# A change to a kernel

A Trainium2 kernel in raw Bass. Each change is traced through the code before it is run; then its result is given, and at the end why.

## The inputs

From the reference program:

~~~python
D_MODEL = 1024
BATCH = 1
SEQ = 256
DEPTH = 2
GRID_W = 64
HEAD_DIM = 64
Q_BLOCK = 128
EPS = 1e-6
A_Q_HEADS = 8
A_KV_HEADS = 2
ROPE_THETA = 10000.0
B_HEADS = 4
B_HEAD_DIM = 128
B_CHUNK = 128
C_HEADS = 8
NA_ROWS = 8
NA_COLS = 16
D_HEADS = 4
D_QK_DIM = 64
D_V_DIM = 2 * D_QK_DIM
T5_BUCKETS = 32
T5_MAX_DIST = 128
MEM_LEN = 256
CA_HEADS = 4
CA_HEAD_DIM = 128
D_FF = 2816
CONV_W = 3
EV_SIZES = (A_Q_HEADS * HEAD_DIM, A_KV_HEADS * HEAD_DIM, A_KV_HEADS * HEAD_DIM,
            B_HEADS * B_HEAD_DIM, B_HEADS * B_HEAD_DIM, B_HEADS * B_HEAD_DIM, B_HEADS * B_HEAD_DIM,
            4 * B_HEADS)
OD_SIZES = (C_HEADS * HEAD_DIM, C_HEADS * HEAD_DIM, C_HEADS * HEAD_DIM,
            2 * D_HEADS * D_QK_DIM, 2 * D_HEADS * D_QK_DIM, D_HEADS * D_V_DIM)
EV_MIX = A_Q_HEADS * HEAD_DIM + B_HEADS * B_HEAD_DIM
OD_MIX = C_HEADS * HEAD_DIM + D_HEADS * D_V_DIM
N_FOX = 6
N_DSA = 5
N_SB = 5
N_IDX_HEADS = 8
IDX_DIM = 64
TOPK_MAX = 256
N_MEM = 256
N_CA_HEADS = 4
def setup_inputs(seed=0):
    out = dict(first_inputs(seed))
    for name, value in second_inputs(seed + 1).items():
        if name != "x":
            out[name + "_2"] = value
    return out
def setup_inputs(seed=0):
    import zlib
    import numpy as np
    out = dict(_drawn_inputs(seed))
    spreads = {}
    factors = {'norm_cross': 8.0,
     'norm_mem': 6.152,
     'ev_attn_qk_gain': 8.0,
     'ev_mlstm_gain': 3.753,
     'od_na_qk_gain': 8.0,
     'od_na_rpb': 3.813,
     'od_diff_qk_gain': 3.853,
     'od_diff_gain': 4.887,
     'ca_qk_gain': 6.947,
     'ffn1_norm_2': 4.981,
     'mix_norm_2': 3.435,
     'b_fgate_2': 57.36,
     'ca_norm_2': 8.0,
     'mem_norm_2': 8.0,
     'ffn2_norm_2': 6.281,
     'final_norm_2': 7.987}
    for name, (base, spread) in spreads.items():
        noise = np.random.default_rng([zlib.crc32(name.encode()), seed]).standard_normal(out[name].shape)
        drawn = base * np.exp(spread * noise) if base else spread * noise
        out[name] = jnp.asarray(drawn.astype(out[name].dtype))
    for name, factor in factors.items():
        out[name] = (out[name] * factor).astype(out[name].dtype)
    return out
~~~

## The kernel

This version passes the check below. Parts that the changes do not touch are left out, as marked.

~~~python
import math
from contextlib import ExitStack
import numpy as np
import concourse.bass as bass
from concourse import mybir
F32 = mybir.dt.float32
F32R = mybir.dt.float32r
I32 = mybir.dt.int32
ALU = mybir.AluOpType
ACT = mybir.ActivationFunctionType
AX_X = mybir.AxisListType.X
P = 128
SEQ = 256
QT = SEQ // P
D = 1024
KT = D // P
HD = 64
D_FF = 2816
FF_STEP = 256
FF_STEPS = D_FF // FF_STEP
FF_LAG = 2
GRID_W = 64
NEG = -1e30
# ... lines 24 to 29 stand in the diff
DEPTH = 2
LOG_EXP = "natural_log_exp_and_others"
HEAD_ROWS = 16
LAM_INIT = 0.8 - 0.6 * math.exp(-0.3 * 1)
TOPK = min(256, SEQ // 4)
def constant_columns():
# ... lines 36 to 43 left out
    before = np.concatenate([(k < q)[:, t, 0:(t + 1) * P] for t in range(QT)], axis=1)
# ... lines 45 to 49 left out
    c0 = np.clip(col - 8, 0, GRID_W - 16)
# ... lines 51 to 74 left out
    for d in (HD, P):
        rows = np.zeros((P, 64))
# ... lines 77 to 79 left out
    for n, scale in (("rows_even", np.where(p < 8, 1.0, eight)), ("rows_odd", np.where(p < 8, 1.0, eight)),
                     ("rows_cross", np.where(p < 4, 1.0, root)), ("rows_cell", root), ("rows_diff", root * (1.0 - LAM_INIT))):
# ... lines 82 to 100 left out
    at, early, where = 0, 0, {}
# ... lines 102 to 104 left out
        early = at if n in EARLY else early
    return where, at, early
def param_rows():
# ... lines 108 to 114 stand in the diff
    small = at
    rows["ffn_conv_w"] = 2 * P
    rows["ffn_conv_b"] = 2 * P + DEPTH * 3 * 44
    return rows, small, rows["ffn_conv_b"] + DEPTH * 44
def build(nc, io):
    ctx = ExitStack()
    with ctx:
# ... lines 122 to 126 left out
        prow, n_small, n_rows = param_rows()
        raw = [sb(f"raw{i}", [P, CHUNK]) for i in range(SLOTS)]
        whi = [sb(f"whi{i}", [P, CHUNK], F32R) for i in range(SETS)]
        wlo = [sb(f"wlo{i}", [P, CHUNK], F32R) for i in range(SETS)]
        xT = sb("xT", [P, KT, SEQ])
        X = [(sb(f"x{n}_hi", [P, KT, SEQ], F32R), sb(f"x{n}_lo", [P, KT, SEQ], F32R)) for n in range(2)]
        ft = sb("ft", [P, 23, SEQ])
        gt = sb("gt", [P, 24, SEQ])
        vt = sb("vt", [P, QT, D])
        wk = sb("wk", [P, 8, 512])
        con = sb("con", [P, n_const])
        cols = sb("cols", [P, 5 * P])
# ... lines 139 to 148 left out
        stat = sb("stat", [P, 4, 24])
        top8 = sb("top8", [P, QT, 8])
        rstd = wk[:, 6:8, :]
        rstd2 = wk[:, 4:6, :]
# ... lines 153 to 163 left out
        mem_out = (gt[:, 8:16, :], gt[:, 16:24, :])
        mem_x = gt[:, 16:24, :]
        mem_rs2, mem_rs = gt[:, 4, :], gt[:, 7, :]
        bank_pairs = [ctx.enter_context(nc.psum_tensor(f"banks{i}", [P, 2, 512], F32)) for i in range(4)]
        banks = [bank_pairs[i // 2][:, i % 2, :] for i in range(8)]
        lin_bank, post_bank = banks[4:6], banks[6:8]
        na_skew = nc.dram_tensor("na_skew", [56, 64, P], F32)
        t5_skew = nc.dram_tensor("t5_skew", [4, SEQ, 512], F32)
        mem_in = [nc.dram_tensor(f"mem_in{i}", [P, KT * SEQ], F32) for i in range(2 * DEPTH)]
        na_bias = gt[:, 0:16, :].rearrange("p (h t) k -> p h t k", t=QT)
# ... lines 174 to 179 stand in the diff
            return con[:, at + lo:at + (w if n is None else lo + n)]
        def C3(name):
            return C(name).rearrange("p (t k) -> p t k", t=QT)
# ... lines 183 to 189 stand in the diff
        pair_probs = [wk[:, i:i + 2, :] for i in (0, 6)]
        pair_probsT = wk[:, 4:6, :]
        TRI = 3 * P
        stick_tmp, stick_soft = ([ft[:, t:t + 3, :].rearrange("p a b -> p (a b)").rearrange("p (j c) -> p j c", c=TRI) for t in tiles]
                                 for tiles in ((9, 12), (0, 3)))
        index_tmp = [wk[:, i, 0:3 * P] for i in (6, 7)]
# ... lines 196 to 203 stand in the diff
                 "qk_spread", "qk_normed", "qk_rot", "qk_roped", "qk_rot_used", "gate_pre", "gate_ln", "gate_lf",
                 "gate_rows", "att_scores", "att_max", "att_exp", "att_prob", "att_pt", "att_pts", "att_o",
                 "att_done", "att_z", "rows_hi", "rows_ready", "idx_scores", "idx_relu", "idx_acc", "ffn_gate", "ffn_up", "ffn_conv0", "ffn_conv",
                 "ffn_tanh", "ffn_act", "ffn_down", "ffn_out", "angle_ready", "lam_dots", "lam_exp",
                 "mem_turned", "mem_copied", "mem_squared", "mem_summed", "mem_ss", "mem_rs", "mem_scale", "mem_scaled", "mem_stored")
        S = {n: sem(n) for n in names}
        stages, chunks, units_of = [], [], []
        on_pool = [False]
        n_of = {}
# ... lines 213 to 217 left out
        def chunk(n, pieces):
# ... lines 219 to 276 left out
        def stage(kind, join=False, fill=None, **f):
            stages.append(dict(kind=kind, join=join, fill=fill or {}, late=on_pool[0], **f))
# ... lines 279 to 284 left out
        def linear(units, norm=None, parts=None, then=None, **more):
# ... lines 286 to 290 left out
        def features(w, buf, c0, n, dst0, post="copy", scale=1.0, dst=ft):
# ... lines 292 to 297 left out
        def values(w, buf, c0, n, v0, post="token"):
# ... lines 299 to 314 left out
        def make_parts(src, n, buf, tile, made, per=1, by=None, scale=1.0):
# ... lines 316 to 319 left out
        def heads_norm(groups, d=None, rows=None, rope=None, gates=None, **more):
            row = 0
# ... lines 322 to 326 left out
        def attention(kind, units, **more):
# ... lines 328 to 342 left out
        def small_heads(buf, qtile, ktile, hs, v0, place, kv=None, bias=None, row=False, **more):
            heads = []
            for h in hs:
                pb, kh = (h % 2) * HD, h if kv is None else kv(h)
                heads.append(dict(q=ft[pb:pb + HD, qtile + h // 2, :], k=ft[pb:pb + HD, ktile + (h // 2 if kv is None else kh), :],
                                  pb=((place + h) % 2) * HD, d=HD, v=vt[:, :, v0 + kh * HD:v0 + (kh + 1) * HD],
                                  bias=None if bias is None else bias(h), row=h if row else None, half=slice(pb, pb + HD)))
# ... lines 350 to 424 left out
        def ffn(norm, then, w_up, w_down, scale, conv_layer):
            s0 = number("ffn", FF_STEPS)
            d0, o0 = number("down", FF_STEPS - 1), number("ffn_out", 4)
# ... lines 428 to 445 left out
            stage("ffn", join=True, steps=steps, s0=s0, d0=d0, o0=o0, scale=scale, conv=conv_layer, norm=norm, then=then, act=act,
                  gate=[lin_bank[(n_of["lin"] + j) % 2] for j in range(2)], last=[units_of[n_of["lin"] - 2 + j] for j in range(2)],
                  c0=number("conv", FF_STEPS) if conv_layer is not None else 0)
# ... lines 449 to 514 left out
        for l in range(DEPTH):
            b = nm["buf"]
            nm, now = fold(prow["mix_norm_2"] + 8 * l, b), nm
            ffn(now, nm, io["ffn1_w_gu_2"][l], io["ffn1_w_down_2"][l], 0.5, None)
            nm, now = fold(prow["ca_norm_2"] + 8 * l, 1 - b), nm
            first_of_hybrid = len(chunks) if l == 0 else first_of_hybrid
            before = hybrid_mixer(now, nm, l)
            nm, now = fold(prow["ffn2_norm_2"] + 8 * l, b), nm
            cross_attention_2(now, nm, DEPTH + l, before, io["ca_w_q_2"][l], io["ca_w_kv_2"][l], io["ca_w_o_2"][l])
# ... lines 524 to 531 stand in the diff
            st["bar"] = bars
        seen = [0] * SLOTS
        for i, c in enumerate(chunks):
            seen[i % SLOTS] += 16 * len(c["pieces"])
# ... lines 536 to 538 left out
        for st in stages:
            for slot in st["fill"].values():
                while reached < slot[0]:
                    chunks[units_of[reached]["chunk"]]["pool"] = st["kind"] in ("attention", "heads", "index") and st["late"]
                    reached += 1
            if st["kind"] == "linear":
                reached = st["units"][-1]["u"] + 1
        by_engine = {True: 0, False: 0}
        for c in chunks:
            c["pool"] = c["pool"] or c.get("on_pool", False)
# ... lines 549 to 554 stand in the diff
        def _(eng):
            def rows(name, src, signal="params_loaded"):
                at, n, done = prow[name], src.shape[0], 0
                while done < n:
                    t, p0 = divmod(at + done, P)
                    k = min(n - done, P - p0)
                    eng.dma_start(prm[p0:p0 + k, t, :], src[done:done + k, :]).then_inc(S[signal], 16)
                    n_param_dmas[0] += signal == "params_loaded"
                    done += k
            def load(i):
# ... lines 565 to 569 left out
                for dst, src in c["pieces"]:
                    eng.dma_start(dst, src).then_inc(loaded[i % SLOTS], 16)
            load(0)
            load(1)
            load(2)
# ... lines 575 to 581 stand in the diff
            for name in ("ev_attn_qk_gain", "od_na_qk_gain", "od_diff_qk_gain"):
                t, p0 = divmod(prow[name], P)
                for half in range(2):
                    eng.dma_start(prm[p0:p0 + 2, t, half * HD:(half + 1) * HD], io[name][0]).then_inc(S["params_loaded"], 16)
                    n_param_dmas[0] += 1
            rows("ffn_conv_w", io["ffn_conv_w"].rearrange("l j (r c) -> (l j r) c", c=P))
# ... lines 588 to 593 stand in the diff
                eng.dma_start(dst, src.partition_broadcast(P)).then_inc(S["vectors_loaded"], 16)
            eng.dma_start(t5_hot, io["t5_onehot"]).then_inc(S["first_vectors_loaded"], 16)
            eng.dma_start(t5_tab[:, :], io["t5_table"]).then_inc(S["first_vectors_loaded"], 16)
            eng.dma_start(lam_in, io["od_diff_lambda"][0].rearrange("a b -> (a b)").partition_broadcast(P)).then_inc(S["first_vectors_loaded"], 16)
            everywhere(gate_bias[:, 0:16], io["ev_gate_bias"][0])
            everywhere(gate_bias[:, 16:28], io["b_fgate_2"].rearrange("l h -> (l h)"))
            def spill(which):
                eng.wait_ge(S["mem_scale"], which + 1)
                for i in range(2):
                    done = (2 * which + i) * (KT + 1)
                    for k in range(KT):
# ... lines 605 to 611 stand in the diff
            for h in range(8):
                eng.dma_start(rpt[7 * h:7 * h + 7, 0:31], io["od_na_rpb"][0, h, 4:11, :]).then_inc(S["rpb_loaded"], 16)
            for h in range(4):
                eng.wait_ge(S["t5_rows_made"], h + 1)
                eng.dma_start(t5_skew.ap()[h].rearrange("(p n) c -> p n c", n=2), t5_rows[:, h, :].unsqueeze(1).to_broadcast([P, 2, 512]))\
                   .then_inc(S["t5_stored"], 16)
            spill(0)
            eng.wait_ge(S["rpb_loaded"], 8 * 16)
            eng.dma_start(na_skew.ap(), rpt.unsqueeze(1).to_broadcast([56, 64, P])).then_inc(S["na_stored"], 16)
            eng.wait_ge(S["na_stored"], 16)
            eng.wait_ge(S["t5_stored"], 16 * 4)
            eng.wait_ge(S["lam_dots"], 1)
            eng.wait_ge(S["mem_stored"], 16 * 2)
            for r in range(4):
                for h in range(8):
                    src = bass.AP(na_skew, (7 * h + 3 - r) * 64 * P + 15, [[P - 1, GRID_W], [64 * P, 4], [1, GRID_W]])
                    dst = na_bias[(r % 2) * 64:(r % 2) * 64 + 64, h, r // 2, :].rearrange("p (a c) -> p a c", c=GRID_W)
                    eng.dma_start(dst, src).then_inc(S["bias_loaded"], 16)
            for t in range(QT):
                src = bass.AP(t5_skew, t * P * 511, [[511, P], [SEQ * 512, 4], [1, SEQ]])
                eng.dma_start(t5_bias[:, :, t, :], src).then_inc(S["bias_loaded"], 16)
            def split(i):
                ch, full = chunks[i], raw[i % SLOTS]
# ... lines 635 to 648 stand in the diff
                    spill(1)
                if c["pool"]:
                    split(i)
        BIAS_DMAS = 34
        @block.tensor
        def _(eng):
            def enter(i, st):
                if i and not st["join"]:
                    eng.drain().then_inc(S["pe_stage"], 1)
# ... lines 658 to 660 left out
                    eng.wait_ge(S["act_stage"], st["bar"])
                    eng.wait_ge(S["dve_stage"], st["bar"])
# ... lines 663 to 731 left out
            def t5_row(h):
                eng.matmul(banks[(0, 3, 6, 0)[h]][:, :], t5_tab[:, h:h + 1].to_broadcast([32, P]), t5_hot, start=True, stop=True)\
                   .then_inc(S["t5_made"], 1)
# ... lines 735 to 743 left out
            def mem_turn(which):
                eng.wait_ge(S["mem_loaded"], 16 * (which + 1))
                if which == 0:
                    eng.wait_ge(S["t5_rows_made"], 3)
                    t5_row(3)
                    eng.wait_ge(S["cols_copied"], 1)
                for b in (1, 2, 3, 0):
                    if which == 0 and b == 0:
                        eng.wait_ge(S["t5_rows_made"], 4)
                    for k in range(2):
                        for t in range(QT):
                            at = k * SEQ + t * P
                            col = (2 * b + k) * P
                            m = eng.transpose(banks[b][:, at:at + P], mem_rows[:, t, col:col + P], ident)
                    m.then_inc(S["mem_turned"], 1)
            def mem_sums(which):
                eng.wait_ge(S["mem_summed"], which + 1)
                flat = mem_sq.rearrange("p k c -> p (k c)")
# ... lines 762 to 773 stand in the diff
                    u = un["u"]
                    if i == 0 and (nm is not None or parts is not None):
                        signal, at, per, tiles = ("xs_ready", KT * nm["n"], 2, 1) if nm is not None else\
                            (parts["signal"], parts["h0"], parts["step"], parts["step"])
                        pairs = [(lin_bank[n["u"] % 2], n["mms"], n["chunk"], lambda u=n["u"]: bank_free(u)) for n in units[0:2]]
# ... lines 779 to 792 left out
            def heads(st):
# ... lines 794 to 863 left out
            def attention(st):
# ... lines 865 to 969 left out
            def index(st):
# ... lines 971 to 979 left out
            def ffn(st):
# ... lines 981 to 985 left out
                def up(j):
                    if j >= 2:
                        eng.wait_ge(S["gate_scaled"], s0 + j - 1)
                        eng.wait_ge(S["val_scaled"], s0 + j - 1)
                    if j == 1:
                        eng.wait_ge(S["norm_ready"], st["norm"]["n"] + 1)
# ... lines 992 to 1003 left out
                def down(j):
# ... lines 1005 to 1007 left out
                    for o in range(KT):
# ... lines 1009 to 1011 left out
                        if j == FF_STEPS - 1 and o % 2 == 1:
                            m.then_inc(S["ffn_out"], 1)
# ... lines 1014 to 1016 left out
                    up(j)
                for j in range(FF_STEPS):
                    if j + FF_LAG < FF_STEPS:
# ... lines 1020 to 1031 stand in the diff
                run[st["kind"]](st)
        @block.scalar
        def _(eng):
            steps = [0]
            def step(ins):
                steps[0] += 1
                return ins.then_inc(S["act_step"], 1)
            def hold():
                eng.wait_ge(S["act_step"], steps[0])
            def enter(i, st):
                if i and not st["join"]:
                    eng.drain().then_inc(S["act_stage"], 1)
                    eng.wait_ge(S["pe_stage"], st["bar"])
                    eng.wait_ge(S["dve_stage"], st["bar"])
                    fill(st, "pre")
            rounded = [0]
            def split_upto(c):
                while rounded[0] <= min(c, len(chunks) - 1):
                    i = rounded[0]
                    rounded[0] += 1
                    ch = chunks[i]
                    eng.wait_ge(loaded[i % SLOTS], ch["loaded"])
                    if ch["mem"] is not None:
                        eng.wait_ge(S["lin_ready"], ch["last"] + 1)
                        eng.activation(X[ch["mem"]][0][:, :, :], raw[i % SLOTS][:, :].rearrange("p (k c) -> p k c", c=SEQ), ACT.Copy)\
                           .then_inc(S["weights_hi"], 1)
                        continue
                    s = ch["set"]
                    if s >= SETS:
                        name, value = chunks[set_chunks[s - SETS]]["release"]
                        eng.wait_ge(S[name], value)
                    eng.activation(whi[s % SETS][:, 0:ch["n"]], raw[i % SLOTS][:, 0:ch["n"]], ACT.Copy).then_inc(S["weights_hi"], 1)
            moved = [0]
            def evac_upto(end):
                while moved[0] < end:
# ... lines 1067 to 1072 left out
                    if "dsts" in un:
                        (a, b, dst, _), = un["dsts"]
                        src = lin_bank[u % 2][:, :].rearrange("p (t c) -> p t c", t=QT)[:, :, a:b]
                    else:
                        dst, src = un["dst"], lin_bank[u % 2][:, 0:un["n"] * SEQ].rearrange("p (n c) -> p n c", c=SEQ)
# ... lines 1078 to 1090 left out
            def norm_pair(nm, p):
# ... lines 1092 to 1094 left out
                for k in (2 * p, 2 * p + 1):
                    eng.activation(X[nm["buf"]][0][:, k, :], xT[:, k, :], ACT.Identity, scale=cols[:, nm["gain"] + k:nm["gain"] + k + 1],
                                   bias=C("zero")).then_inc(S["xs_hi"], 1)
                eng.activation(squares[p].rearrange("p (k c) -> p k c", c=SEQ), two, ACT.Square).then_inc(S["sq_ready"], 1)
            def roots_of(total, y, y2, done):
                step(eng.activation(y, total, ACT.Ln, scale=1.0 / D, bias=C("eps")))
                hold()
                step(eng.activation(y, y, ACT.Exp, scale=-0.5))
                hold()
                eng.activation(y2, y, ACT.Square).then_inc(done, 1)
# ... lines 1105 to 1108 left out
            def start(st):
                eng.dma_start(rows_in, io["x"][0].rearrange("(t p) c -> p t c", p=P)).then_inc(S["x_loaded"], 16)
                eng.dma_start(con[:, 0:n_early], io["consts"][:, 0:n_early]).then_inc(S["consts_loaded"], 16)
                eng.dma_start(prm[0:16, 0, :], io["norm_mix"].rearrange("l (r c) -> (l r) c", c=P)).then_inc(S["gains_loaded"], 16)
# ... lines 1113 to 1120 left out
                eng.dma_start(mem_rows, io["mem"][0].rearrange("(t p) c -> p t c", p=P)).then_inc(S["mem_loaded"], 16)
            def rest_of_tables():
                eng.dma_start(con[:, n_early:], io["consts"][:, n_early:]).then_inc(S["more_consts_loaded"], 16)
                eng.wait_ge(S["cols_turned"], 2)
                eng.activation(cols[:, 16:4 * P], banks[1][:, 16:4 * P], ACT.Copy)
                eng.activation(cols[:, 4 * P:n_rows], banks[2][:, 0:n_rows - 4 * P], ACT.Copy).then_inc(S["cols_copied"], 1)
                eng.wait_ge(S["lam_dots"], 1)
                eng.activation(lam[:, 2:4], lam[:, 0:2], ACT.Exp).then_inc(S["lam_exp"], 1)
            def mem_turned(which):
                for i, b in enumerate((1, 2, 3, 0)):
                    eng.wait_ge(S["mem_turned"], 4 * which + i + 1)
                    eng.activation(mem_x[:, 2 * b:2 * b + 2, :], banks[b][:, :].rearrange("p (n c) -> p n c", c=SEQ), ACT.Copy).then_inc(S["mem_copied"], 1)
                eng.wait_ge(S["mem_copied"], 4 * which + 4)
                eng.activation(mem_sq, mem_x, ACT.Square).then_inc(S["mem_squared"], 1)
            def mem_roots(which):
                eng.preload_act_table_set(LOG_EXP)
                eng.wait_ge(S["mem_ss"], which + 1)
                roots_of(post_bank[0][:, 0:SEQ], mem_rs, mem_rs2, S["mem_rs"])
            def sines():
# ... lines 1140 to 1152 stand in the diff
                        eng.wait_ge(S["parts_made"], parts["m0"] + k + 1)
                    else:
                        eng.wait_ge(S[parts["made"][0]], parts["made"][1] + k // parts["per"] + 1)
                    eng.activation(X[parts["buf"]][0][:, parts["tile"] + k, :], parts["src"][:, k, :], ACT.Copy, scale=parts["scale"])\
                       .then_inc(S["parts_hi"], 1)
            def linear(st):
                nm, parts, then, units = st["norm"], st["parts"], st["then"], st["units"]
                mem, feeds = st.get("mem"), st.get("feeds")
                if st.get("spread"):
                    eng.dma_start(spread, io["spread"]).then_inc(S["spread_loaded"], 16)
# ... lines 1163 to 1166 left out
                for i, un in enumerate(units):
                    split_upto(un["chunk"] + 2)
                    if i == 0 and nm is not None:
                        norm_roots(nm)
                    evac_upto(un["u"] + 1)
# ... lines 1172 to 1177 stand in the diff
                    if mem and i == mem["at"][0]:
                        mem_turned(mem["which"])
                    if mem and i == mem["at"][1] + 1:
# ... lines 1181 to 1185 left out
            def heads(st):
# ... lines 1187 to 1192 left out
                for i, g in enumerate(st["groups"] if st["rope"] else ()):
                    eng.wait_ge(S["qk_roped"], st["r0"] + i + 1)
                    eng.activation(g["x"], banks[(3, 7)[i % 2]][:, 0:g["n"] * SEQ].rearrange("p (n c) -> p n c", c=SEQ), ACT.Copy).then_inc(S["qk_rot_used"], 1)
# ... lines 1196 to 1199 left out
            def norms_of_heads(st):
                g0, R = st["g0"], st["rows"]
                for i, g in enumerate(st["groups"]):
                    if i >= 4:
                        eng.wait_ge(S["qk_sq_used"], g0 + i - 3)
                    eng.activation(wk[:, i % 4, 0:g["n"] * SEQ].rearrange("p (n c) -> p n c", c=SEQ), g["x"], ACT.Square).then_inc(S["qk_sq"], 1)
# ... lines 1206 to 1230 left out
            def attention(st):
# ... lines 1232 to 1234 left out
            def in_units(st):
# ... lines 1236 to 1238 left out
                def exps(i):
# ... lines 1240 to 1243 left out
                    for j, h in enumerate(un["heads"]):
                        for t in range(QT):
                            n = keys(un, t)
                            p = pair_probs[b][:, j, t * SEQ:t * SEQ + n]
                            src = sc[:, j0 + j, t * SEQ:t * SEQ + n] if h["bias"] is None else p
# ... lines 1249 to 1287 left out
            def dual(st):
# ... lines 1289 to 1300 left out
                def back(i):
# ... lines 1302 to 1305 left out
                    eng.activation(probsT_flat[b], pt[0], ACT.Copy).then_inc(S["att_pts"], 1)
# ... lines 1307 to 1312 left out
            def index(st):
                for h in range(8):
# ... lines 1315 to 1318 left out
                    eng.activation(index_tmp[h % 2], banks[h % 2][:, 0:3 * P], ACT.Relu).then_inc(S["idx_relu"], 1)
            def ffn(st):
                if st["conv"] == DEPTH - 1:
                    eng.dma_start(mem_rows, io["mem_2"][0].rearrange("(t p) c -> p t c", p=P)).then_inc(S["mem_loaded"], 16)
                    eng.dma_start(posi, io["positions_2"][0].partition_broadcast(P)).then_inc(S["positions_loaded"], 16)
                for j in range(FF_STEPS):
                    s = st["s0"] + j
# ... lines 1326 to 1331 stand in the diff
                        for half in range(2):
                            for i in range(2):
                                r = half * 22 + 2 * j + i
                                w1 = prow["ffn_conv_w"] + (st["conv"] * 3 + 1) * 44 + r
                                cb = prow["ffn_conv_b"] + st["conv"] * 44 + r
                                m = eng.activation(wk[:, 2 + half, i * SEQ:(i + 1) * SEQ], wk[:, half, i * SEQ:(i + 1) * SEQ], ACT.Identity,
                                                   scale=cols[:, w1:w1 + 1], bias=cols[:, cb:cb + 1])
# ... lines 1339 to 1341 left out
                        eng.wait_ge(S["ffn_conv"], st["c0"] + j + 1)
                        src = wk[:, 2, :]
                    else:
                        eng.wait_ge(S["gate_scaled"], s + 1)
                        src = wk[:, 0, :]
                    eng.activation(wk[:, 5, :], src, ACT.Tanh, scale=0.5).then_inc(S["ffn_tanh"], 1)
                    if j >= FF_LAG:
                        split_upto(st["steps"][j - FF_LAG]["down"][0] + 2)
                split_upto(st["steps"][-1]["down"][0] + 2)
# ... lines 1351 to 1364 stand in the diff
                run[st["kind"]](st)
        @block.vector
        def _(eng):
            steps = [0]
            def step(ins):
                steps[0] += 1
                return ins.then_inc(S["dve_step"], 1)
            def hold():
                eng.wait_ge(S["dve_step"], steps[0])
            def enter(i, st):
                if i and not st["join"]:
                    eng.drain().then_inc(S["dve_stage"], 1)
                    eng.wait_ge(S["pe_stage"], st["bar"])
                    eng.wait_ge(S["act_stage"], st["bar"])
# ... lines 1379 to 1383 left out
            def split_upto(c):
                while subtracted[0] <= min(c, len(chunks) - 1):
                    i = subtracted[0]
                    subtracted[0] += 1
                    ch = chunks[i]
                    if ch["pool"]:
                        continue
                    n, full = ch["n"], raw[i % SLOTS]
                    eng.wait_ge(S["weights_hi"], i + 1)
                    if ch["mem"] is not None:
                        hi, lo = X[ch["mem"]]
                        eng.tensor_tensor(lo[:, :, :], full[:, :].rearrange("p (k c) -> p k c", c=SEQ), hi[:, :, :].bitcast(F32), ALU.subtract)\
                           .then_inc(S["weights_split"], 1)
                        continue
                    s = ch["set"] % SETS
                    eng.tensor_tensor(wlo[s][:, 0:n], full[:, 0:n], whi[s][:, 0:n].bitcast(F32), ALU.subtract).then_inc(S["weights_split"], 1)
# ... lines 1400 to 1443 left out
            def norm_lo(nm, p):
                hi, lo = X[nm["buf"]]
                for k in (2 * p, 2 * p + 1):
                    eng.wait_ge(S["xs_hi"], KT * nm["n"] + k + 1)
                    eng.scalar_tensor_tensor(out=lo[:, k, :], in0=xT[:, k, :], scalar=cols[:, nm["gain"] + k:nm["gain"] + k + 1],
                                             in1=hi[:, k, :].bitcast(F32), op0=ALU.mult, op1=ALU.subtract).then_inc(S["xs_ready"], 1)
                if p:
                    eng.wait_ge(S["sq_ready"], 4 * nm["n"] + p + 1)
                    hold()
                    total = eng.tensor_tensor(squares[0], squares[0], squares[p], ALU.add)
# ... lines 1454 to 1457 left out
            def newton(y, y2, total, d_eps, half, done, scale=None):
                step(eng.scalar_tensor_tensor(out=y2, in0=total, scalar=d_eps, in1=y2, op0=ALU.add, op1=ALU.mult))
                hold()
                step(eng.tensor_scalar(y2, y2, -half, 1.5, ALU.mult, ALU.add))
                hold()
                if scale is None:
                    eng.tensor_tensor(y, y, y2, ALU.mult).then_inc(done, 1)
                else:
                    eng.scalar_tensor_tensor(out=y, in0=y, scalar=scale, in1=y2, op0=ALU.mult, op1=ALU.mult).then_inc(done, 1)
# ... lines 1467 to 1473 left out
                eng.tensor_copy(rr[:, :], C("zero").to_broadcast([P, 512]))
# ... lines 1475 to 1490 left out
                    eng.tensor_copy(t5_rows[:, h, :], banks[(0, 3, 6, 0)[h]][:, :]).then_inc(S["t5_rows_made"], 1)
# ... lines 1492 to 1501 left out
            def mem_sums(which):
# ... lines 1503 to 1506 left out
                eng.tensor_tensor(flat[:, 0:512], flat[:, 0:512], flat[:, 512:1024], ALU.add).then_inc(S["mem_summed"], 1)
            def mem_roots(which):
                eng.wait_ge(S["mem_rs"], which + 1)
                newton(mem_rs, mem_rs2, post_bank[0][:, 0:SEQ], D * EPS, 0.5 / D, S["mem_scale"])
                eng.wait_ge(S["mem_scale"], which + 1)
            def angles():
# ... lines 1513 to 1526 left out
                step(eng.tensor_scalar(turns, turns, magic, None, ALU.subtract))
                hold()
                src = ang
                for part in (6.28125, 0.0019350051879882812, 2 * math.pi - 6.28125 - 0.0019350051879882812):
                    step(eng.scalar_tensor_tensor(out=red, in0=turns, scalar=-part, in1=src, op0=ALU.mult, op1=ALU.add))
# ... lines 1532 to 1544 stand in the diff
                    src = parts["src"][:, k, :]
                    eng.wait_ge(S[parts["made"][0]], parts["made"][1] + k + 1)
                    eng.scalar_tensor_tensor(out=src, in0=parts["by"][:, k, :], scalar=1.0, in1=src, op0=ALU.add, op1=ALU.mult)\
                       .then_inc(S["parts_made"], 1)
                for k in range(first, end):
                    eng.wait_ge(S["parts_hi"], parts["h0"] + k + 1)
                    eng.scalar_tensor_tensor(out=lo[:, parts["tile"] + k, :], in0=parts["src"][:, k, :], scalar=parts["scale"],
                                             in1=hi[:, parts["tile"] + k, :].bitcast(F32), op0=ALU.mult, op1=ALU.subtract).then_inc(S["parts_ready"], 1)
            def linear(st):
                nm, parts, then, units, mem = st["norm"], st["parts"], st["then"], st["units"], st.get("mem")
# ... lines 1555 to 1557 left out
                for i, un in enumerate(units):
# ... lines 1559 to 1561 left out
                    if i == 2 and st.get("tokens"):
                        eng.wait_ge(S["tok_norm"], st["t0"] + 1)
                        eng.tensor_copy(rstd_tok[:, :], post_bank[1][:, SEQ:SEQ + QT]).then_inc(S["tok_ready"], 1)
                        eng.wait_ge(S["tok_ready"], st["t0"] + 1)
# ... lines 1566 to 1571 stand in the diff
                        rest_of_tables()
                    if st.get("angle") and i == 2:
                        angles()
                    if mem and i == mem["at"][1] - 1:
# ... lines 1576 to 1584 left out
            def heads(st):
# ... lines 1586 to 1588 left out
                if st["d"]:
# ... lines 1590 to 1593 left out
                    for i, g in enumerate(gs):
                        eng.wait_ge(S["qk_spread"], g0 + i + 1)
                        norms = banks[i % 4][:, 0:g["n"] * SEQ].rearrange("p (n c) -> p n c", c=SEQ)
                        eng.scalar_tensor_tensor(out=g["x"], in0=g["x"], scalar=cols[:, g["gain"]:g["gain"] + 1], in1=norms,
                                                 op0=ALU.mult, op1=ALU.mult).then_inc(S["qk_normed"], 1)
# ... lines 1599 to 1626 left out
                eng.tensor_tensor(z, z, st["bias"].unsqueeze(1).to_broadcast([P, QT, w]), ALU.add).then_inc(S["gate_pre"], 1)
# ... lines 1628 to 1634 left out
            def attention(st):
# ... lines 1636 to 1638 left out
            def in_units(st):
# ... lines 1640 to 1642 left out
                def maxima(i):
                    u, b, un, j0 = u0 + i, i % 2, units[i], i % bufs
                    heads = un["heads"]
# ... lines 1646 to 1684 left out
                def output(i):
                    u, un = u0 + i, units[i]
                    rows, columns = un["at"]
# ... lines 1688 to 1716 left out
            def dual(st):
# ... lines 1718 to 1721 left out
                def front(i):
                    u, b, un = st["u0"] + i, i % bufs, units[i]
                    eng.wait_ge(S["att_scores"], u + 1)
                    for s in range(2):
                        for t in range(QT):
                            if kind == "difference":
                                src, bias = bank(b, s)[:, t], un["bias"][:, t]
                            else:
                                src, bias = bank(b, 1)[:, s], C3(("causal", "anticausal")[s])[:, t]
# ... lines 1731 to 1780 left out
            def index(st):
# ... lines 1782 to 1818 left out
            def ffn(st):
                nm = st["norm"]
                for j in range(FF_STEPS):
# ... lines 1822 to 1836 left out
                    if st["conv"] is not None:
# ... lines 1838 to 1853 left out
                        eng.wait_ge(S["ffn_conv"], st["c0"] + j + 1)
                    e, f = wk[:, 5, :], wk[:, 4, :]
                    eng.wait_ge(S["gate_scaled"], s + 1)
                    eng.wait_ge(S["val_scaled"], s + 1)
# ... lines 1858 to 1864 left out
                    hi, lo = (a[:, j % 2, :] for a in st["act"])
                    step(eng.tensor_copy(hi, f))
                    hold()
                    eng.tensor_tensor(lo, f, hi.bitcast(F32), ALU.subtract).then_inc(S["ffn_act"], 1)
# ... lines 1869 to 1871 left out
                then = st["then"]
                for b in range(4):
                    eng.wait_ge(S["ffn_out"], st["o0"] + b + 1)
                    x = xT[:, 2 * b:2 * b + 2, :]
                    eng.scalar_tensor_tensor(out=x, in0=banks[b][:, :].rearrange("p (n c) -> p n c", c=SEQ), scalar=st["scale"], in1=x,
                                             op0=ALU.mult, op1=ALU.add).then_inc(S["x_added"], 1)
                    if then is not None and b:
# ... lines 1879 to 1886 stand in the diff
                    run[st["kind"]](st)
_INS = ["x", "mem", "t5_table", "norm_mix", "norm_cross", "norm_mem", "norm_ffn", "ev_w_in", "ev_gate_bias",
        "ev_attn_qk_gain", "ev_mlstm_gain", "ev_w_out", "od_w_in", "od_na_qk_gain", "od_na_rpb", "od_diff_qk_gain",
        "od_diff_lambda", "od_diff_gain", "od_w_out", "ca_w_q", "ca_w_kv", "ca_qk_gain", "ca_w_o", "ffn_w_up",
# ... lines 1891 to 1894 left out
def kernel(**inputs):
# ... lines 1896 to 1902 left out
    io = {n: nc.dram_tensor(f"in_{n}", a.shape, mybir.dt.from_np(a.dtype), kind="ExternalInput").ap() for n, a in arrays.items()}
    io["out"] = nc.dram_tensor("out_0", (1, SEQ, D), F32, kind="ExternalOutput").ap()
# ... lines 1905 to 1907 left out
~~~

## The check

Each version is built for the chip and then run in the instruction-level simulator with its race detector on. The run must end, and the outputs must be finite and agree with the reference within bounds. A version can fail by a data race, a semaphore race, a deadlock, NaN or inf, wrong values, a read of memory that it has not written, or a refusal by the build. The simulator fills memory that was never written with NaN and refuses most reads of bytes that still belong to an earlier tile.

## Change 1, to the kernel above

~~~diff
--- before.py
+++ after.py
@@ -24,6 +24,7 @@
 TAKEN = -3e38
 EPS = 1e-6
 CHUNK = 2048
+PIECE = 128
 SLOTS = 3
 SETS = 3
 COLS = CHUNK // KT
@@ -108,7 +109,7 @@
     rows, at = {}, 0
     for n, count in (("norm_mix", 16), ("norm_cross", 16), ("norm_mem", 16), ("norm_ffn", 16),
                      ("ffn1_norm_2", 16), ("mix_norm_2", 16), ("ca_norm_2", 16), ("mem_norm_2", 16),
-                     ("ffn2_norm_2", 16), ("final_norm_2", 8), ("ev_mlstm_gain", 4), ("od_diff_gain", 4),
+                     ("ffn2_norm_2", 16), ("ev_mlstm_gain", 4), ("od_diff_gain", 4),
                      ("ca_qk_gain", 4), ("ev_attn_qk_gain", 2), ("od_na_qk_gain", 2), ("od_diff_qk_gain", 2)):
         rows[n] = at
         at += count
@@ -174,6 +175,8 @@
         t5_bias = gt[:, 16:24, :].rearrange("p (h t) k -> p h t k", t=QT)
         spread = ft[0:HEAD_ROWS, 19:23, :].rearrange("p a b -> p (a b)")
         rows_in = ft[:, 0:8, :].rearrange("p (t k) c -> p t (k c)", t=QT)
+        rows_out, final_gain = rows_in, vt[:, 0, :]
+        out_total, out_rs, out_rs2 = (stat[:, i, 0:QT] for i in range(3))
         prm = wk[:, 0:2, :].rearrange("p a (b c) -> p (a b) c", c=P)
         def C(name, lo=0, n=None):
             at, w = where[name]
@@ -183,7 +186,6 @@
         ident = C("ident")
         cosp, sinp = C("cos_axial"), C("sin_axial")
         posi = gt[:, 0, :].bitcast(I32)
-        square = wk[:, 0:4, :].rearrange("p a b -> p (a b)").rearrange("p (k c) -> p k c", c=SEQ)
         probs = [wk[:, i, :].rearrange("p (t k) -> p t k", t=QT) for i in (0, 1, 6, 7)]
         other = [[wk[:, i, :].rearrange("p (t k) -> p t k", t=QT) for i in pair] for pair in ((2, 3), (6, 7))]
         probsT_flat = [wk[:, i, :] for i in (4, 5)]
@@ -196,8 +198,8 @@
         loaded = [sem(f"weights_loaded{i}") for i in range(SLOTS)]
         names = ("x_loaded", "consts_loaded", "more_consts_loaded", "spread_loaded", "gains_loaded", "params_loaded", "mem_loaded",
                  "first_vectors_loaded", "vectors_loaded", "positions_loaded", "rpb_loaded", "na_stored",
-                 "t5_stored", "bias_loaded", "rpt_zeroed", "t5_made", "t5_rows_made", "out_stored", "out_sq",
-                 "out_ss", "out_rs", "out_norm", "pe_stage", "act_stage", "dve_stage", "dve_step", "act_step",
+                 "t5_stored", "bias_loaded", "rpt_zeroed", "t5_made", "t5_rows_made", "out_stored", "final_gain_loaded",
+                 "out_sq", "out_ss", "out_rs", "out_norm", "out_gained", "out_rows_by_dve", "out_rows_by_act", "pe_stage", "act_stage", "dve_stage", "dve_step", "act_step",
                  "turned", "x_turned", "x_copied", "cols_turned", "cols_copied", "sq_ready", "sq_summed", "ss_ready", "rs_ready", "lin_ready", "lin_free", "lin_moved",
                  "weights_hi", "weights_split", "weights_split_pool", "parts_made", "merged", "parts_hi", "parts_ready", "xs_hi", "xs_ready", "x_added", "norm_ready",
                  "tok_norm", "tok_ready", "gated", "gate_scaled", "val_scaled", "qk_sq", "qk_sq_used", "qk_rs", "qk_rows",
@@ -524,8 +526,7 @@
             now = nm
             nm = fold(prow["ffn1_norm_2"] + 8 * (l + 1), b) if l + 1 < DEPTH else None
             ffn(now, nm, io["ffn2_w_gu_2"][l], io["ffn2_w_down_2"][l], 0.5, None)
-        stage("norm", src=xT, gain=prow["final_norm_2"])
-        stage("leave")
+        stage("leave", join=True, o0=n_of["ffn_out"] - 4, s1=n_of["ffn"])
         bars = 0
         for i, st in enumerate(stages):
             bars += 0 if st["join"] or i == 0 else 1
@@ -549,6 +550,8 @@
             by_engine[c["pool"]] += 1
             c["split"] = (S["weights_split_pool" if c["pool"] else "weights_split"], by_engine[c["pool"]])
         more_consts_at = min(i for i, st in enumerate(stages) if st["kind"] == "heads")
+        def out_part(t, half):
+            return io["out"][0, t * P:(t + 1) * P, half * 512:(half + 1) * 512]
         block = ctx.enter_context(nc.Block())
         n_param_dmas = [0]
         @block.sync
@@ -575,7 +578,6 @@
             for name in ("norm_cross", "norm_mem", "norm_ffn", "ffn1_norm_2", "mix_norm_2", "ca_norm_2",
                          "mem_norm_2", "ffn2_norm_2"):
                 rows(name, io[name].rearrange("l (r c) -> (l r) c", c=P))
-            rows("final_norm_2", io["final_norm_2"].rearrange("(r c) -> r c", c=P))
             for name in ("ev_mlstm_gain", "od_diff_gain"):
                 rows(name, io[name][0].rearrange("(r c) -> r c", c=P))
             rows("ca_qk_gain", io["ca_qk_gain"].rearrange("l g c -> (l g) c"))
@@ -588,6 +590,9 @@
             rows("ffn_conv_b", io["ffn_conv_b"].rearrange("l (r c) -> (l r) c", c=P))
             for i in range(3, len(chunks)):
                 load(i)
+            for half in range(2):
+                eng.wait_ge(S["out_rows_by_dve"], half + 1)
+                eng.dma_start(out_part(0, half), rows_out[:, 0, half * 512:(half + 1) * 512]).then_inc(S["out_stored"], 16)
         @block.gpsimd
         def _(eng):
             def everywhere(dst, src):
@@ -605,7 +610,10 @@
                         gain = prow[("norm_mem", "mem_norm_2")[which]] + KT * i + k
                         eng.tensor_scalar(mem_out[i][:, k, :], mem_x[:, k, :], cols[:, gain:gain + 1], None, ALU.mult).then_inc(S["mem_scaled"], 1)
                     eng.wait_ge(S["mem_scaled"], done + KT)
-                    eng.tensor_tensor(mem_out[i], mem_out[i], mem_rs.unsqueeze(1).to_broadcast([P, KT, SEQ]), ALU.mult).then_inc(S["mem_scaled"], 1)
+                    for k in range(KT):
+                        for c0 in range(0, SEQ, PIECE):
+                            m = eng.tensor_tensor(mem_out[i][:, k, c0:c0 + PIECE], mem_out[i][:, k, c0:c0 + PIECE], mem_rs[:, c0:c0 + PIECE], ALU.mult)
+                    m.then_inc(S["mem_scaled"], 1)
                     eng.wait_ge(S["mem_scaled"], done + KT + 1)
                     eng.dma_start(mem_in[2 * which + i].ap(), mem_out[i].rearrange("p k c -> p (k c)")).then_inc(S["mem_stored"], 16)
             eng.wait_ge(S["rpt_zeroed"], 1)
@@ -635,14 +643,14 @@
                 eng.wait_ge(S["weights_hi"], i + 1)
                 if ch["mem"] is not None:
                     hi, lo = X[ch["mem"]]
-                    for k in range(0, KT, 2):
-                        m = eng.tensor_tensor(lo[:, k:k + 2, :], full[:, k * SEQ:(k + 2) * SEQ].rearrange("p (k c) -> p k c", c=SEQ),
-                                              hi[:, k:k + 2, :].bitcast(F32), ALU.subtract)
+                    for at in range(0, CHUNK, PIECE):
+                        k, c0 = divmod(at, SEQ)
+                        m = eng.tensor_tensor(lo[:, k, c0:c0 + PIECE], full[:, at:at + PIECE], hi[:, k, c0:c0 + PIECE].bitcast(F32), ALU.subtract)
                     m.then_inc(S["weights_split_pool"], 1)
                     return
                 s = ch["set"] % SETS
-                for at in range(0, ch["n"], 512):
-                    m = eng.tensor_tensor(wlo[s][:, at:at + 512], full[:, at:at + 512], whi[s][:, at:at + 512].bitcast(F32), ALU.subtract)
+                for at in range(0, ch["n"], PIECE):
+                    m = eng.tensor_tensor(wlo[s][:, at:at + PIECE], full[:, at:at + PIECE], whi[s][:, at:at + PIECE].bitcast(F32), ALU.subtract)
                 m.then_inc(S["weights_split_pool"], 1)
             for i, c in enumerate(chunks):
                 if i == first_of_hybrid:
@@ -762,12 +770,6 @@
                 for i in range(2):
                     m = eng.matmul(post_bank[0][:, 0:SEQ], C("add128"), flat[:, i * SEQ:(i + 1) * SEQ], start=i == 0, stop=i == 1)
                 m.then_inc(S["mem_ss"], 1)
-            def norm(st):
-                for half in range(2):
-                    eng.wait_ge(S["out_sq"], half + 1)
-                    for k in range(4 * half, 4 * half + 4):
-                        m = eng.matmul(post_bank[0][:, 0:SEQ], C("add128"), square[:, k, :], start=k == 0, stop=k == KT - 1)
-                m.then_inc(S["out_ss"], 1)
             def linear(st):
                 nm, parts, units = st["norm"], st["parts"], st["units"]
                 for i, un in enumerate(units):
@@ -1020,12 +1022,16 @@
                         up(j + FF_LAG)
                     down(j)
             def leave(st):
-                for t in range(QT):
-                    for b in range(2):
-                        for k in range(4):
-                            m = eng.transpose(banks[2 * t + b][:, k * P:(k + 1) * P], square[:, 4 * b + k, t * P:(t + 1) * P], ident)
-                        m.then_inc(S["turned"], 1)
-            run = dict(start=start, norm=norm, linear=linear, heads=heads, attention=attention,
+                eng.wait_ge(S["gate_scaled"], st["s1"])
+                eng.wait_ge(S["val_scaled"], st["s1"])
+                for p in range(4):
+                    eng.wait_ge(S["x_added"], st["o0"] + p + 1)
+                    for t in range(QT):
+                        for k in (2 * p, 2 * p + 1):
+                            m = eng.transpose(banks[4 + 2 * t + p // 2][:, (k % 4) * P:(k % 4 + 1) * P], xT[:, k, t * P:(t + 1) * P], ident)
+                        if p % 2:
+                            m.then_inc(S["turned"], 1)
+            run = dict(start=start, linear=linear, heads=heads, attention=attention,
                        index=index, ffn=ffn, leave=leave)
             for i, st in enumerate(stages):
                 enter(i, st)
@@ -1140,13 +1146,6 @@
                 eng.wait_ge(S["angle_ready"], 1)
                 eng.activation(sinp, wk[:, 2, 0:SEQ], ACT.Sin)
                 eng.activation(cosp, wk[:, 2, SEQ:], ACT.Sin)
-            def norm(st):
-                for half in range(2):
-                    eng.activation(square[:, 4 * half:4 * half + 4, :], st["src"][:, 4 * half:4 * half + 4, :], ACT.Square)\
-                       .then_inc(S["out_sq"], 1)
-                eng.preload_act_table_set(LOG_EXP)
-                eng.wait_ge(S["out_ss"], 1)
-                roots_of(post_bank[0][:, 0:SEQ], rstd[:, 0, 0:SEQ], rstd2[:, 0, 0:SEQ], S["out_rs"])
             def parts_hi(parts, first, end):
                 for k in range(first, end):
                     if parts["by"] is not None:
@@ -1172,6 +1171,8 @@
                     if feeds is not None:
                         parts_hi(feeds, 2 * i, 2 * i + 2)
                     if then is not None:
+                        if un is not units[-1]:
+                            split_upto(units[i + 1]["chunk"] + 2)
                         norm_pair(then, i)
                     if i == 1 and st.get("first"):
                         rest_of_tables()
@@ -1326,6 +1327,8 @@
                     if j == 0:
                         split_upto(st["steps"][0]["gate"][0] + 2)
                         norm_roots(st["norm"])
+                        if st["then"] is None:
+                            eng.dma_start(final_gain, io["final_norm_2"].partition_broadcast(P)).then_inc(S["final_gain_loaded"], 16)
                     split_upto(st["steps"][j]["val"][0] + 2)
                     if st["conv"] is not None:
                         eng.wait_ge(S["val_scaled"], s + 1)
@@ -1351,14 +1354,23 @@
                 for p in range(4 if st["then"] is not None else 0):
                     norm_pair(st["then"], p)
             def leave(st):
-                for t in range(QT):
-                    for b in range(2):
-                        eng.wait_ge(S["turned"], 2 * t + b + 1)
-                        step(eng.activation(rows_in[:, t, b * 512:(b + 1) * 512], banks[2 * t + b][:, :], ACT.Copy))
-                hold()
-                eng.dma_start(io["out"][0].rearrange("(t p) c -> p t c", p=P), rows_in).then_inc(S["out_stored"], 16)
-                eng.wait_ge(S["out_stored"], 16)
-            run = dict(start=start, norm=norm, linear=linear, heads=heads, attention=attention,
+                for half in range(2):
+                    for t in range(QT):
+                        eng.wait_ge(S["turned"], 2 * half + t + 1)
+                        eng.activation(wk[:, 2 * half + t, :], banks[4 + 2 * t + half][:, :], ACT.Square, accum_out=stat[:, half, 4 + t:5 + t]).then_inc(S["out_sq"], 1)
+                eng.preload_act_table_set(LOG_EXP)
+                eng.wait_ge(S["out_ss"], 1)
+                roots_of(out_total, out_rs, out_rs2, S["out_rs"])
+                eng.wait_ge(S["out_norm"], 1)
+                eng.wait_ge(S["out_gained"], 4)
+                for half in range(2):
+                    row = rows_out[:, 1, half * 512:(half + 1) * 512]
+                    eng.activation(row, row, ACT.Identity, scale=out_rs[:, 1:2], bias=C("zero")).then_inc(S["out_rows_by_act"], 1)
+                for half in range(2):
+                    eng.wait_ge(S["out_rows_by_act"], half + 1)
+                    eng.dma_start(out_part(1, half), rows_out[:, 1, half * 512:(half + 1) * 512]).then_inc(S["out_stored"], 16)
+                eng.wait_ge(S["out_stored"], 16 * 4)
+            run = dict(start=start, linear=linear, heads=heads, attention=attention,
                        index=index, ffn=ffn, leave=leave)
             for i, st in enumerate(stages):
                 enter(i, st)
@@ -1532,13 +1544,6 @@
                     hold()
                     src = red
                 eng.tensor_scalar(red, red, 3.1415925, -3.1415925, ALU.min, ALU.max).then_inc(S["angle_ready"], 1)
-            def norm(st):
-                eng.wait_ge(S["out_rs"], 1)
-                newton(rstd[:, 0, 0:SEQ], rstd2[:, 0, 0:SEQ], post_bank[0][:, 0:SEQ], D * EPS, 0.5 / D, S["out_norm"])
-                eng.wait_ge(S["out_norm"], 1)
-                for k in range(KT):
-                    eng.scalar_tensor_tensor(out=square[:, k, :], in0=st["src"][:, k, :], scalar=cols[:, st["gain"] + k:st["gain"] + k + 1],
-                                             in1=rstd[:, 0, 0:SEQ], op0=ALU.mult, op1=ALU.mult)
             def parts_lo(parts, first, end):
                 hi, lo = X[parts["buf"]]
                 for k in range(first, end if parts["by"] is not None else first):
@@ -1566,6 +1571,8 @@
                     evac_upto(un["u"] + 1)
                     if feeds is not None and i:
                         parts_lo(feeds, 2 * i - 2, 2 * i)
+                    if then is not None and un is not units[-1]:
+                        split_upto(units[i + 1]["chunk"] + 2)
                     if then is not None and i:
                         norm_lo(then, i - 1)
                     if i == 1 and st.get("first"):
@@ -1879,8 +1886,25 @@
                         norm_lo(then, b - 1)
                 if then is not None:
                     norm_lo(then, 3)
-            run = dict(start=start, norm=norm, linear=linear, heads=heads, attention=attention,
-                       index=index, ffn=ffn)
+            def leave(st):
+                eng.wait_ge(S["final_gain_loaded"], 16)
+                for half in range(2):
+                    for t in range(QT):
+                        eng.wait_ge(S["out_sq"], 2 * half + t + 1)
+                        if half and t:
+                            eng.tensor_tensor(out_total, stat[:, 0, 4:4 + QT], stat[:, 1, 4:4 + QT], ALU.add).then_inc(S["out_ss"], 1)
+                        eng.tensor_tensor(rows_out[:, t, half * 512:(half + 1) * 512], banks[4 + 2 * t + half][:, :],
+                                          final_gain[:, half * 512:(half + 1) * 512], ALU.mult).then_inc(S["out_gained"], 1)
+                eng.wait_ge(S["out_rs"], 1)
+                eng.wait_ge(S["out_ss"], 1)
+                newton(out_rs, out_rs2, out_total, D * EPS, 0.5 / D, S["out_norm"])
+                eng.wait_ge(S["out_norm"], 1)
+                eng.wait_ge(S["out_gained"], 4)
+                for half in range(2):
+                    row = rows_out[:, 0, half * 512:(half + 1) * 512]
+                    eng.tensor_scalar(row, row, out_rs[:, 0:1], None, ALU.mult).then_inc(S["out_rows_by_dve"], 1)
+            run = dict(start=start, linear=linear, heads=heads, attention=attention,
+                       index=index, ffn=ffn, leave=leave)
             for i, st in enumerate(stages):
                 enter(i, st)
                 if st["kind"] in run:
~~~

### Trace

1. Hunks in order.
- `PIECE = 128` is added.
- `param_rows` drops `final_norm_2` (8 rows).
- New views: `rows_out` (`ft` tiles 0 to 7), `final_gain` (`vt[:, 0, :]`), and three `[P, 2]` columns in `stat`. `square` is removed.
- Semaphores `final_gain_loaded`, `out_gained`, `out_rows_by_dve` and `out_rows_by_act` are added.
- The stages `norm` and `leave` become one joined `leave` with `o0` and `s1`.
- Sync drops a parameter load and gains two output DMAs.
- Pool works in pieces of 128, in `spill` and in `split`.
- PE `norm` is removed, and `leave` transposes `xT` into banks 4 to 7.
- ACT `norm` is removed, `linear` splits weights earlier, `ffn` loads the gain, and `leave` is rewritten.
- DVE `norm` is removed, `linear` splits earlier, and `leave` is new.

2. Row table. Nine groups of 16 end at 144. Then `ev_mlstm_gain` = 144, `od_diff_gain` = 148, `ca_qk_gain` = 152, and the pairs sit at 156, 158 and 160, so `small` = 162. Each two-row pair stays inside tile 1 (28, 30, 32), as `prm[p0:p0 + 2, t, ...]` requires. Convolution rows stay fixed at 256. `n_param_dmas` is counted while loads are emitted, so the missing load lowers it by itself. Nothing printed still uses `prow["final_norm_2"]`.

3. Pool pieces. For a full chunk, `range(0, 2048, 128)` gives at = 0, 128, ..., 1920. In the memory branch at = 128 gives k = 0, c0 = 128, at = 1024 gives k = 4, c0 = 0, and at = 1920 gives k = 7, c0 = 128. All 8 x 256 elements are covered. Could a shorter `n` break it? The last piece overreaches by under 128 and stays inside 2048, less than the old 512 step could. In `spill`, operands are `[P, 128]` slices of `mem_out[i]` and `mem_rs`, and each core keeps its own partitions. The one increment is on the last piece. The Trainium skill's GPSIMD page says that consecutive Pool instructions are no barrier between cores. Here no piece reads another piece's output, and each core runs its own shares in order, so the last completion covers all pieces.

4. Earlier splits in `linear`. ACT at i = 0 now calls `split_upto(units[1]["chunk"] + 2)` before `norm_pair(then, 0)`; with one chunk per unit that is chunk c+3. It waits for the release of the set held by chunk c, whose matmuls are unit 0's. At i = 1 it reaches c+4, released by unit 1, for which the call waits. If c+4 is a memory chunk, the wait is `lin_ready >= last + 1`. Even with `last` being unit 3, PE needs bank `u % 2` freed from unit 1, which DVE's `evac_upto` handles before DVE's own call, and weights c+3, split at i = 0. DVE at i = 1 waits for `weights_hi`, and its later `norm_lo(then, 0)` needs only ACT's `norm_pair` of i = 0. At the last unit the guard skips the call. PE's own sum of `then` is in left-out lines; the printed DVE code gathers squares into `squares[0]` first. No printed cycle.

5. Joined `leave` on PE. `s1 = n_of["ffn"]` equals the last `s0` + 11, and step s waits elsewhere use `s + 1`, so `gate_scaled` and `val_scaled` at `s1` mean the last step's two PSUM results are consumed. Banks 4 and 5 are `lin_bank`, banks 6 and 7 `post_bank`. The norm's readers of `post_bank` ended before `norm_ready`, for which PE waits in `up(1)`. Which banks hold the value halves is left out; either way `val_scaled` covers them.

6. Does `x_added >= o0 + p + 1` really mean this FFN's update p? DVE adds b = 0..3 under `ffn_out` at `st["o0"] + b + 1`, incrementing `x_added` once each. With `o0 = n_of["ffn_out"] - 4`, the two counts agree if only FFNs increment `x_added`. Projections also update `xT`, in evacuation lines that are left out. If those incremented `x_added`, the wait would pass early and the transposes would race the adds. Every printed instruction carries at most one increment, and a projection's evacuation must already free its bank through `bank_free(u)`, which favours FFN-only counting. The printed lines do not settle this fully.

7. PE transposes. p = 0: banks 4 and 6, columns 0 to 255. p = 1: columns 256 to 511, then `turned` = 1 (t = 0) and 2 (t = 1). p = 3 ends banks 5 and 7 with 3 and 4. ACT waits for `2 * half + t + 1` and reads bank `4 + 2 * t + half`: 4, 6, 5, 7 for 1, 2, 3, 4. These match. DVE reads the same bank only after `out_sq` reaches that number, so ACT and DVE never share a bank. PE has by then moved to 5 and 7 while 4 and 6 are read, so the PSUM page's collision rule is kept.

8. Statistics. Squares land in `wk` tiles 0 to 3; the FFN's earlier users of these precede `x_added`, then `turned`. Accumulators go to `stat[:, half, 4 + t]`, apart from columns 0:2. DVE adds `stat[:, 0, 4:6]` and `stat[:, 1, 4:6]` only after `out_sq` = 4, signalling `out_ss`. ACT waits for that, takes Ln with scale 1/1024, then Exp and Square, with holds between. DVE waits for `out_rs` and its own `out_ss`, then runs `newton` with holds. Each sum runs over 1024 features of token t*128 + p, which is the right norm. The fused add `total + D*EPS` is unchanged.

9. `final_gain`. Only the last FFN has `then` None in the printed loop. ACT issues the DMA after `norm_roots`, whose PE sums follow the last attention's matmuls in PE order, so reads of `vt` are over. DVE waits for `final_gain_loaded` 16 before its first read. The source is one-dimensional with 1024 elements, since the old code split it as `(r c)`. No printed FFN buffer lies in `vt`.

10. `rows_out` over `ft` 0 to 7. DVE first writes after `out_sq`, hence after `turned`, hence after PE's last down matmuls. The multiply takes one PSUM input and one SBUF input, which is legal. Row block 0 is scaled by DVE after `out_norm` and `out_gained` 4. Row block 1 is scaled by ACT after the same two waits. They touch disjoint bytes.

11. Stores. Sync waits for `out_rows_by_dve` 1 and 2 and stores (0, 0) and (0, 1). ACT waits for its own 1 and 2 and stores (1, 0) and (1, 1). Four DMAs give 64, and ACT waits for 16 * 4, which is reachable only when all four have landed. The old `out_stored` wait left with its block. `norm` is gone from all three `run` tables, and no stage names it.

12. Weighing: every printed chain closes with matching counts. The riskiest new access is PE reading `xT` in the joined stage; `eng.wait_ge(S["x_added"], st["o0"] + p + 1)` closes it provided that `x_added` counts FFN updates alone. Otherwise a data race would come first. The forecast is a pass, with that one reservation.

Verdict before the run: it passes the check (chance of passing: 75 in 100).

### Result

The version passed the check. It also gave the right result on a Trainium2 chip.

## Why change 1 passed

A near version failed with a data race:

~~~text
PsumBankConflict: PSUM bank conflict (core 0): Activation READ(banks2) and the earlier DVE READ(banks2) both use PSUM bank 4, partitions 0-31, and nothing orders them: the earlier instruction is DVE instruction #2142 and engine Activation is only synchronized with DVE instructions through #2139.
Prior Instruction I-26684 : DVE TensorTensor wait:S[turned]>=1 out=[dt.float32@ft_set:[[5888, 128], [1, 512]]] in=[dt.float32@banks2_set:[[1024, 128], [1, 512]], dt.float32@vt_set:[[2048, 128], [1, 512]]] op=AluOpType.mult  update:S[out_gained]++1
[cut]
~~~

From that version to this one:

~~~diff
--- before.py
+++ after.py
@@ -1358,5 +1358,5 @@
                     for t in range(QT):
                         eng.wait_ge(S["turned"], 2 * half + t + 1)
-                        eng.activation(wk[:, t, :], banks[4 + 2 * t + half][:, :], ACT.Square, accum_out=stat[:, half, 4 + t:5 + t]).then_inc(S["out_sq"], 1)
+                        eng.activation(wk[:, 2 * half + t, :], banks[4 + 2 * t + half][:, :], ACT.Square, accum_out=stat[:, half, 4 + t:5 + t]).then_inc(S["out_sq"], 1)
                 eng.preload_act_table_set(LOG_EXP)
                 eng.wait_ge(S["out_ss"], 1)
@@ -1891,9 +1891,9 @@
                 for half in range(2):
                     for t in range(QT):
-                        eng.wait_ge(S["turned"], 2 * half + t + 1)
+                        eng.wait_ge(S["out_sq"], 2 * half + t + 1)
+                        if half and t:
+                            eng.tensor_tensor(out_total, stat[:, 0, 4:4 + QT], stat[:, 1, 4:4 + QT], ALU.add).then_inc(S["out_ss"], 1)
                         eng.tensor_tensor(rows_out[:, t, half * 512:(half + 1) * 512], banks[4 + 2 * t + half][:, :],
                                           final_gain[:, half * 512:(half + 1) * 512], ALU.mult).then_inc(S["out_gained"], 1)
-                eng.wait_ge(S["out_sq"], 4)
-                eng.tensor_tensor(out_total, stat[:, 0, 4:4 + QT], stat[:, 1, 4:4 + QT], ALU.add).then_inc(S["out_ss"], 1)
                 eng.wait_ge(S["out_rs"], 1)
                 eng.wait_ge(S["out_ss"], 1)
~~~

The place most easily broken is the joined `leave`, where ACT and DVE both read the transposed banks. ACT waits for `turned` and squares `banks[4 + 2 * t + half]`. DVE multiplies the same bank by `final_gain`.

DVE's `eng.wait_ge(S["out_sq"], 2 * half + t + 1)` keeps this right. ACT raises `out_sq` on the completing `activation`, and the banks go 4, 6, 5, 7 for counts 1, 2, 3, 4. DVE can therefore enter bank 4 only after ACT has left it.

The near version had `eng.wait_ge(S["turned"], 2 * half + t + 1)` in that place, the same wait as ACT's. Its message shows the result: DVE's TensorTensor with `wait:S[turned]>=1`, reading `banks2` and `vt_set`, and an Activation read of `banks2`, both on PSUM bank 4. ACT was synchronized with DVE only through #2139, while the multiply was #2142.

Both accesses are reads, and they still conflict. The message states this, and the Trainium skill's PSUM page agrees: a ScalarE read and a VectorE read of one bank and quadrant at once raise `PSUM_COLLISION`, reads against reads included. The near version on a chip: not run.

The same hunk also puts the `out_total` sum at `half and t`, after `out_sq` has reached 4, so the accumulators are complete when DVE adds them.

The trace in hindsight. The forecast was right. Step 7 decided it: it matched banks 4, 6, 5, 7 to `turned` and `out_sq` and concluded that ACT and DVE never share a bank, which is the point the near version broke. Recounted: rows end at 162, `turned` runs 1 to 4, four stores give 64. One clause of step 7 is wrong: when `turned` reaches 1 and ACT may read bank 4, PE has not yet moved to banks 5 and 7 but may still be writing bank 6 for p = 1, t = 1. Bank 6 is not bank 4, so the conclusion of step 7 stands. Step 6 rested on left-out lines: whether `x_added` counts only FFN updates. The simulator run raised no race there, and the values agreed with the reference, also on the chip. Parts of steps 4 and 5, PE's handling of `then` and the banks of the value halves, rested on left-out lines too; no fault showed there.

To carry over. When a change makes ACT and DVE both read a PSUM bank that PE has filled, check that one reader is ordered after the other's completion, by a wait on its count as here or through a chain of waits, and not only after PE's fill, because the PSUM page counts two reads of one bank and quadrant at once as a collision.
